# A change to a kernel

A Trainium2 kernel in Tile for eight cores. Each change is traced through the code before it is run; then its result is given, and at the end why.

## The inputs

From the reference program:

~~~python
D_MODEL = 1024
BATCH = 1
SEQ = 1024
DEPTH = 1
N_META = 16
ATTN_HEADS = 8
HEAD_DIM = D_MODEL // 16
D_ATTN = ATTN_HEADS * HEAD_DIM
CONV_GROUPS = 8
D_CONV = D_MODEL // 2
CONV_WIDTH = 3
D_MIX = D_ATTN + D_CONV
Q_BLOCK = 128
EPS = 1e-6
SPLIT_SIZES = (D_ATTN, D_ATTN, D_ATTN, ATTN_HEADS, D_ATTN, D_CONV, D_CONV, D_CONV, D_CONV)
D_IN = sum(SPLIT_SIZES)
SPLIT_POINTS = tuple(int(s) for s in np.cumsum(SPLIT_SIZES)[:-1])
kernel_name = "hymba_fox_shortconv_hybrid"
_drawn_inputs = setup_float32
def setup_float32(seed: int = 0) -> dict:
    key = jax.random.key(0)
    ks = jax.random.split(key, 10)
    f32 = jnp.float32
    x = jax.random.normal(ks[0], (BATCH, SEQ, D_MODEL), f32)
    meta = jax.random.normal(ks[1], (N_META, D_MODEL), f32)
    norm_g = 1.0 + 0.02 * jax.random.normal(ks[2], (DEPTH, D_MODEL), f32)
    w_in = jax.random.normal(ks[3], (DEPTH, D_MODEL, D_IN), f32) * D_MODEL ** -0.5
    b_f = jax.random.uniform(ks[4], (DEPTH, ATTN_HEADS), f32, minval=1.0, maxval=5.0)
    conv_w = jax.random.normal(ks[5], (DEPTH, CONV_WIDTH, D_CONV), f32) * CONV_WIDTH ** -0.5
    attn_norm_g = 1.0 + 0.02 * jax.random.normal(ks[6], (DEPTH, D_ATTN), f32)
    conv_norm_g = 1.0 + 0.02 * jax.random.normal(ks[7], (DEPTH, D_CONV), f32)
    w_out = jax.random.normal(ks[8], (DEPTH, D_MIX, D_MODEL), f32) * D_MIX ** -0.5
    final_norm_g = 1.0 + 0.02 * jax.random.normal(ks[9], (D_MODEL,), f32)
    return {"x": x, "meta": meta, "norm_g": norm_g, "w_in": w_in, "b_f": b_f,
            "conv_w": conv_w, "attn_norm_g": attn_norm_g, "conv_norm_g": conv_norm_g,
            "w_out": w_out, "final_norm_g": final_norm_g}
def setup_float32(seed=0):
    import zlib
    import numpy as np
    out = dict(_drawn_inputs(seed))
    spreads = {}
    factors = {'norm_g': 2.755, 'attn_norm_g': 7.539, 'conv_norm_g': 8.0, 'final_norm_g': 2.846}
    for name, (base, spread) in spreads.items():
        noise = np.random.default_rng([zlib.crc32(name.encode()), seed]).standard_normal(out[name].shape)
        drawn = base * np.exp(spread * noise) if base else spread * noise
        out[name] = __import__('jax').numpy.asarray(drawn.astype(out[name].dtype))
    for name, factor in factors.items():
        out[name] = (out[name] * factor).astype(out[name].dtype)
    return out
def setup_inputs():
    return {k: jnp.asarray(v).astype(jnp.bfloat16) for k, v in setup_float32(0).items()}
~~~

## The kernel

This version passes the check below.

~~~python
import numpy as np
import concourse.bass as bass
from concourse import mybir
from concourse.libnrt import PhysicalAddress, get_dma_mask_from_physical, logical_to_physical_core_id
BF = mybir.dt.bfloat16
F32 = mybir.dt.float32
ALU = mybir.AluOpType
AF = mybir.ActivationFunctionType
EPS = 1e-6
NCH = 4
CW = 256
NT = 8
def input_shard_spec():
    return {}
def _phys(arm):
    first = arm.logical - arm.logical % 8
    return [logical_to_physical_core_id(first + d, arm.node_id_4, trn_type="TRN2") for d in range(8)]
def _spread(me, phys, per):
    taken = 0
    out = [0] * 8
    order = sorted(range(8), key=lambda d: bin(get_dma_mask_from_physical(me, phys[d])).count("1"))
    for d in order:
        free = get_dma_mask_from_physical(me, phys[d]) & ~taken
        mine = [e for e in range(16) if free >> e & 1][:per]
        assert len(mine) == per
        out[d] = sum(1 << e for e in mine)
        taken |= out[d]
    return out
def _xfer(src, dst, phys, mask, sem):
    pa = PhysicalAddress.from_phys(phys)
    return bass.RemoteDMATransfer(
        dma_engine_mask=mask,
        srcs=[src],
        dsts=[bass.Dst(dst, rid=pa.rid, pnc=pa.pnc, write_sem=sem.sem)],
        alu_op=0,
    )
def kernel(tc, ins, outs):
    nc = tc.nc
    x, meta, w_in, w_out, out = ins["x"], ins["meta"], ins["w_in"], ins["w_out"], outs[0]
    nc.scalar.preload_act_table_set("natural_log_exp_and_others")
    pid = nc.sync.partition_id()
    eye = np.eye(128, dtype=np.float32)
    tri = np.triu(np.ones((128, 128), np.float32))
    far = np.triu(np.full((128, 128), 1e30, np.float32), 1)
    blk = np.zeros((128, 128), np.float32)
    blk[64:, 64:] = 1.0 / 64
    sel = (np.arange(128)[:, None] % 32 == np.arange(128)[None, :] % 32).astype(np.float32)
    eye_d = nc.inline_tensor(eye)
    consts = nc.inline_tensor(np.concatenate([tri, far, blk, sel], axis=1))
    with (
        tc.sbuf_pool(name="sb", bufs=1) as sb,
        tc.sbuf_pool(name="wk", bufs=2) as wk,
        tc.psum_pool(name="pst", bufs=2) as pst,
        tc.psum_pool(name="psp", bufs=2) as psp,
        tc.psum_pool(name="pss", bufs=2) as pss,
        tc.psum_pool(name="psm", bufs=2) as psm,
    ):
        xm = sb.tile([128, 1024], BF, name="xm")
        xc_ = [sb.tile([128, 2, 1024], BF, name=f"x{c}") for c in range(NCH)]
        W = sb.tile([128, 8, 514], BF, name="W")
        cst = sb.tile([128, 512], F32, name="cst")
        eyef = sb.tile([128, 128], F32, name="eyef")
        gn = sb.tile([128, 128], BF, name="gn")
        gcol = sb.tile([128, 8], F32, name="gcol")
        bfb = sb.tile([128, 1], BF, name="bfb")
        gv = sb.tile([128, 1], BF, name="gv")
        cw = sb.tile([128, 3], BF, name="cw")
        wo = sb.tile([128, 8, 1024], BF, name="wo")
        xr = sb.tile([128, NCH, 256], BF, name="xr")
        fg = sb.tile([128, 256], BF, name="fg")
        def ld_x(c):
            nc.sync.dma_start(out=xc_[c][:], in_=x[0, 256 * c:256 * c + 256, :].rearrange("(t p) n -> p t n", p=128))
        def ld_w(slot, base):
            nc.sync.dma_start(
                out=W[:, :, 64 * slot:64 * slot + 64],
                in_=w_in[0, :, bass.ds(pid * 64 + base, 64)].rearrange("(k p) n -> p k n", p=128),
            )
        nc.vector.memset(xm[:], 0.0)
        nc.vector.memset(gn[:], 0.0)
        nc.sync.dma_start(out=xc_[0][:, 0, :], in_=x[0, 0:128, :])
        nc.scalar.dma_start(out=xc_[0][:, 1, :], in_=x[0, 128:256, :])
        nc.scalar.dma_start(out=eyef[:], in_=eye_d[:, :])
        nc.scalar.dma_start(out=gn[0:8, :], in_=ins["norm_g"][0].rearrange("(k p) -> k p", p=128))
        nc.scalar.dma_start(out=xm[0:16, :], in_=meta[:, :])
        for slot, base in ((0, 512), (1, 2568), (2, 0), (3, 3080), (7, 1024)):
            ld_w(slot, base)
        nc.sync.dma_start(out=W[:, :, 512:513], in_=w_in[0, :, bass.ds(pid + 1536, 1)].rearrange("(k p) o -> p k o", p=128))
        nc.sync.dma_start(out=bfb[:], in_=ins["b_f"][0:1, bass.ds(pid, 1)].partition_broadcast(128).rearrange("p a o -> p (a o)"))
        nc.sync.dma_start(out=cst[:], in_=consts[:, :])
        nc.sync.dma_start(out=cw[64:128, :], in_=ins["conv_w"][0, :, bass.ds(pid * 64, 64)].rearrange("w c -> c w"))
        ld_w(6, 2056)
        ld_x(1)
        for slot, base in ((4, 1544), (5, 3592)):
            ld_w(slot, base)
        nc.sync.dma_start(out=gv[0:64, :], in_=ins["attn_norm_g"][0:1, bass.ds(pid * 64, 64)].rearrange("o c -> c o"))
        nc.sync.dma_start(out=gv[64:128, :], in_=ins["conv_norm_g"][0:1, bass.ds(pid * 64, 64)].rearrange("o c -> c o"))
        ld_x(2)
        ld_x(3)
        nc.sync.dma_start(out=wo[0:64, :, :], in_=w_out[0, 0:512, :].rearrange("(r p) n -> p r n", p=64))
        nc.sync.dma_start(out=wo[64:128, :, :], in_=w_out[0, 512:1024, :].rearrange("(r p) n -> p r n", p=64))
        for j in range(4):
            nc.sync.dma_start(
                out=xr[32 * j:32 * j + 32, :, :],
                in_=x[0, :, 256 * j:256 * j + 256].rearrange("(c r w) n -> r w c n", c=NCH, r=8)[bass.ds(pid, 1)].rearrange("o w c n -> (o w) c n"),
            )
            nc.sync.dma_start(out=fg[32 * j:32 * j + 32, :], in_=ins["final_norm_g"][256 * j:256 * j + 256].partition_broadcast(32))
        eyeb = sb.tile([128, 128], BF, name="eyeb")
        blkb = sb.tile([128, 128], BF, name="blkb")
        trib = sb.tile([128, 128], BF, name="trib")
        lfh = sb.tile([128, 9], BF, name="lfh")
        lfl = sb.tile([128, 9], BF, name="lfl")
        epsc = sb.tile([128, 1], F32, name="epsc")
        onec = sb.tile([128, 1], F32, name="onec")
        zeroc = sb.tile([128, 1], F32, name="zeroc")
        gvf = sb.tile([128, 1], F32, name="gvf")
        cwf = sb.tile([128, 3], F32, name="cwf")
        bff = sb.tile([128, 1], F32, name="bff")
        nc.vector.memset(epsc[:], EPS)
        nc.vector.memset(onec[:], 1.0)
        nc.vector.memset(zeroc[:], 0.0)
        nc.vector.tensor_copy(eyeb[:], eyef[:])
        TRI, FAR, SEL = cst[:, 0:128], cst[:, 128:256], cst[:, 384:512]
        uT = sb.tile([128, 8, 1040], BF, name="uT")
        kg = sb.tile([128, 1040], BF, name="kg")
        qz = sb.tile([128, 1024], BF, name="qz")
        pT = sb.tile([128, 1040], F32, name="pT")
        vn = sb.tile([128, 8, 64], BF, name="vn")
        vm = sb.tile([128, 64], BF, name="vm")
        lf = sb.tile([128, 9], F32, name="lf")
        cb = sb.tile([128, 1040], F32, name="cb")
        sz = sb.tile([128, 1024], BF, name="sz")
        yo2 = [sb.tile([128, 128], BF, name=f"yo{i}") for i in range(2)]
        sq2 = [sb.tile([128, CW], BF, name=f"sq{i}") for i in range(2)]
        mixs = [sb.tile([128, CW], BF, name=f"mix{c}") for c in range(NCH)]
        ma = [sb.tile([128, 8, 32], BF, name=f"ma{c}") for c in range(NCH)]
        ob = [sb.tile([128, 8, 256], BF, name=f"ob{c}") for c in range(NCH)]
        nc.gpsimd.memset(qz[:], 0.0)
        nc.gpsimd.memset(vm[:], 0.0)
        for t in yo2 + sq2:
            nc.gpsimd.memset(t[:], 0.0)
        def g_fold(eng, s0, s1):
            for k in range(8):
                e1 = 64 * s1 + (s1 == 8)
                eng.tensor_scalar(W[:, k, 64 * s0:e1], W[:, k, 64 * s0:e1], gcol[:, k:k + 1], None, ALU.mult)
        gt = psm.tile([128, 128], BF, name="gt", tag="pm")
        nc.tensor.transpose(gt[:], gn[:], eyeb[:])
        nc.vector.tensor_copy(gcol[:], gt[:, 0:8])
        def late_consts():
            nc.vector.tensor_copy(trib[:], TRI)
            nc.vector.tensor_copy(blkb[:], cst[:, 256:384])
            nc.vector.tensor_copy(gvf[:], gv[:])
            nc.vector.tensor_copy(cwf[64:128], cw[64:128])
            nc.vector.tensor_copy(bff[:], bfb[:])
        def evac_tp(dst, src, eng):
            if eng == 0:
                nc.vector.tensor_copy(dst, src)
            else:
                nc.scalar.copy(dst, src)
        def norm(srcs, sq_dve=()):
            n = len(srcs)
            ssq = wk.tile([128, 3], F32, name="ssq")
            rs = wk.tile([128, 3], F32, name="rs")
            junk = wk.tile([128, 1024], BF, name="junk")
            us = []
            for i, src in enumerate(srcs):
                if i in sq_dve:
                    junk2 = wk.tile([128, 1024], BF, name="junk2")
                    nc.vector.tensor_tensor_reduce(junk2[:], src, src, 1.0, 0.0, ALU.mult, ALU.add, ssq[:, i:i + 1])
                else:
                    nc.scalar.activation(junk[:], src, AF.Square, accum_out=ssq[:, i:i + 1])
            nc.scalar.activation(rs[:, 0:n], ssq[:, 0:n], AF.Ln, scale=1.0 / 1024, bias=epsc[:])
            nc.scalar.activation(rs[:, 0:n], rs[:, 0:n], AF.Exp, scale=-0.5)
            for i, src in enumerate(srcs):
                u = wk.tile([128, 1024], BF, name="u", bufs=5)
                nc.vector.tensor_scalar(u[:], src, rs[:, i:i + 1], None, ALU.mult)
                us.append(u)
            return us
        def transp(u, col0, ncol, eng):
            tp = pst.tile([128, 8, 128], BF, name="tp")
            for k in range(8):
                nc.tensor.transpose(tp[:, k, :], u[:, 128 * k:128 * k + 128], eyeb[:])
            evac_tp(uT[:, :, col0:col0 + ncol], tp[:, :, 0:ncol], eng)
        def project(s0, c0, n):
            ps = psp.tile([128, 272], F32, name="pj")
            for k in range(8):
                nc.tensor.matmul(ps[:, 0:n], lhsT=W[:, k, 64 * s0:64 * s0 + 128], rhs=uT[:, k, c0:c0 + n], start=k == 0, stop=k == 7)
            return ps
        H = slice(64, 128)
        st = {}
        def span(c):
            return (0, 272) if c == 0 else (16 + 256 * c, 256)
        def G1(c):
            c0, n = span(c)
            ps = project(0, c0, n)
            nc.scalar.copy(kg[:, c0:c0 + n], ps[:, 0:n])
        def G2(c):
            c0, n = span(c)
            x0 = 16 + 256 * c
            o = x0 - c0
            ps = project(2, c0, n)
            nc.scalar.activation(qz[0:64, 256 * c:256 * c + 256], ps[0:64, o:o + 256], AF.Copy, scale=-0.125)
            nc.vector.tensor_tensor(pT[H, c0:c0 + n], ps[H, 0:n], kg[H, c0:c0 + n], ALU.mult)
            t1 = wk.tile([128, CW], F32, name="t1")
            nc.vector.tensor_scalar(t1[H], pT[H, x0:x0 + 256], cwf[H, 2:3], None, ALU.mult)
            nc.vector.scalar_tensor_tensor(t1[H], pT[H, x0 - 1:x0 + 255], cwf[H, 1:2], t1[H], ALU.mult, ALU.add)
            nc.vector.scalar_tensor_tensor(t1[H], pT[H, x0 - 2:x0 + 254], cwf[H, 0:1], t1[H], ALU.mult, ALU.add)
            st["t1", c] = t1
        def V(c):
            tiles = ([-1] if c == 0 else []) + [2 * c, 2 * c + 1]
            m = len(tiles)
            ps = psp.tile([128, 272], F32, name="pj")
            for t, j in enumerate(tiles):
                c0 = 0 if j < 0 else 16 + 128 * j
                for k in range(8):
                    nc.tensor.matmul(ps[:, 65 * t:65 * t + 65], lhsT=uT[:, k, c0:c0 + 128], rhs=W[:, k, 448:513], start=k == 0, stop=k == 7)
            p3 = ps[:, 0:65 * m].rearrange("p (t n) -> p t n", n=65)
            if c == 0:
                nc.vector.tensor_copy(vm[0:16, :], ps[0:16, 0:64])
            nc.vector.tensor_copy(vn[:, 2 * c:2 * c + 2, :], p3[:, m - 2:m, 0:64])
            z = wk.tile([128, 3], F32, name="fz")
            a = wk.tile([128, 3], F32, name="fa")
            mn = wk.tile([128, 3], F32, name="fm")
            nc.vector.tensor_scalar(z[:, 0:m].unsqueeze(2), p3[:, :, 64:65], bff[:], None, ALU.add)
            nc.vector.tensor_scalar(mn[:, 0:m], z[:, 0:m], 0.0, None, ALU.min)
            nc.vector.scalar_tensor_tensor(a[:, 0:m], mn[:, 0:m], 2.0, z[:, 0:m], ALU.mult, ALU.subtract)
            nc.scalar.activation(a[:, 0:m], a[:, 0:m], AF.Exp)
            nc.scalar.activation(a[:, 0:m], a[:, 0:m], AF.Ln, bias=onec[:])
            l0 = tiles[0] + 1
            nc.vector.tensor_tensor(lf[:, l0:l0 + m], mn[:, 0:m], a[:, 0:m], ALU.subtract)
            nc.vector.tensor_copy(lfh[:, l0:l0 + m], lf[:, l0:l0 + m])
            nc.vector.tensor_tensor(lfl[:, l0:l0 + m], lf[:, l0:l0 + m], lfh[:, l0:l0 + m], ALU.subtract)
        def CS(c):
            for j in ([-1] if c == 0 else []) + [2 * c, 2 * c + 1]:
                c0, n = (0, 16) if j < 0 else (16 + 128 * j, 128)
                ps = psm.tile([128, 256], F32, name="pm", tag="pm")
                nc.tensor.matmul(ps[:, 0:n], lhsT=lfh[:, j + 1:j + 2].broadcast_to([128, 128]), rhs=trib[:, 0:n], start=True, stop=False)
                nc.tensor.matmul(ps[:, 0:n], lhsT=lfl[:, j + 1:j + 2].broadcast_to([128, 128]), rhs=trib[:, 0:n], start=False, stop=True)
                prev = zeroc[:] if j < 0 else cb[:, c0 - 1:c0]
                nc.vector.tensor_scalar(cb[:, c0:c0 + n], ps[:, 0:n], prev, None, ALU.add)
                if j >= 0:
                    cm = wk.tile([128, 128], F32, name="cm", bufs=3)
                    nc.gpsimd.tensor_tensor(cm[:], cb[:, c0:c0 + n], FAR, ALU.add)
                    st["cm", j] = cm
        def Gb(c):
            x0 = 16 + 256 * c
            y = wk.tile([128, CW], F32, name="y")
            ps = project(5, x0, 256)
            nc.vector.tensor_tensor(y[H], ps[H, 0:256], st["t1", c][H], ALU.mult)
            sq = sq2[c % 2]
            nc.gpsimd.tensor_tensor(sq[H], y[H], y[H], ALU.mult)
            st["y", c] = y
        def Gz(c):
            x0 = 16 + 256 * c
            ps = project(4, x0, 256)
            e = wk.tile([128, CW], F32, name="e")
            nc.scalar.activation(e[:], ps[:, 0:256], AF.Exp, scale=-1.0)
            nc.scalar.activation(e[:], e[:], AF.Ln, bias=onec[:])
            nc.scalar.activation(e[:], e[:], AF.Exp, scale=-1.0)
            nc.vector.scalar_tensor_tensor(sz[:, 256 * c:256 * c + 256], ps[:, 0:256], gvf[:], e[:], ALU.mult, ALU.mult)
        def BLK(c):
            y = st["y", c]
            pm = psm.tile([128, 256], F32, name="pm", tag="pm")
            nc.tensor.matmul(pm[:], lhsT=blkb[:], rhs=sq2[c % 2][:], start=True, stop=True)
            r = wk.tile([128, CW], F32, name="r")
            nc.scalar.activation(r[H], pm[H], AF.Ln, bias=epsc[H])
            nc.scalar.activation(r[H], r[H], AF.Exp, scale=-0.5)
            nc.gpsimd.tensor_tensor(y[H], y[H], r[H], ALU.mult)
            nc.gpsimd.tensor_tensor(mixs[c][H, :], y[H], sz[H, 256 * c:256 * c + 256], ALU.mult)
        def S_segs(i):
            d0 = 16 + 128 * i
            if d0 <= 384:
                return [(0, d0 + 128, True)]
            h = 384 if d0 < 800 else 464
            if d0 - h + 128 <= 512:
                return [(0, h, False), (h, d0 + 128 - h, True)]
            return [(0, h, False), (h, d0 - h, False), (d0, 128, True)]
        def S(i, part=None):
            nx = 128 * i
            d0 = 16 + nx
            segs = S_segs(i)
            if part is None or part == 0:
                st["sp", i] = wk.tile([128, 1040], F32, name="sp", bufs=3)
                st["mt", i] = wk.tile([128, 4], F32, name="mt", bufs=4)
                st["mi", i] = (3.0e38, 0)
            for a0, w, has_d in (segs if part is None else segs[part:part + 1]):
                sp, mt = st["sp", i], st["mt", i]
                mx, s = st["mi", i]
                Sp = pss.tile([128, 512], F32, name="S")
                nc.tensor.matmul(Sp[:, 0:w], lhsT=qz[:, nx:nx + 128], rhs=kg[:, a0:a0 + w], start=True, stop=True)
                wf = w - 128 if has_d else w
                if wf:
                    nc.vector.tensor_tensor_reduce(sp[:, a0:a0 + wf], Sp[:, 0:wf], cb[:, a0:a0 + wf], 1.0, mx, ALU.add, ALU.min, mt[:, s:s + 1])
                    mx, s = mt[:, s:s + 1], s + 1
                if has_d:
                    nc.vector.tensor_tensor_reduce(sp[:, d0:d0 + 128], Sp[:, wf:w], st["cm", i][:], 1.0, mx, ALU.add, ALU.min, mt[:, s:s + 1])
                    mx, s = mt[:, s:s + 1], s + 1
                    n = d0 + 128
                    P = wk.tile([128, 1040], BF, name="P", bufs=3)
                    l = wk.tile([128, 1], F32, name="l", bufs=4)
                    nc.scalar.activation(P[:, 0:n], sp[:, 0:n], AF.Exp, scale=-1.0, bias=mx, accum_out=l[:])
                    l2 = wk.tile([128, 1], F32, name="l2", bufs=4)
                    nc.vector.tensor_scalar(l2[:], l[:], l[:], EPS, ALU.mult, ALU.mult)
                    st["P", i], st["l2", i] = P, l2
                st["mi", i] = (mx, s)
        def TP(i, eng):
            P = st["P", i]
            PT = wk.tile([128, 9, 128], BF, name="PT", bufs=3)
            nb_ = i + 2
            cuts = [0, nb_] if nb_ <= 4 else [0, nb_ // 2, nb_]
            for x, (b0, b1) in enumerate(zip(cuts[:-1], cuts[1:])):
                tp = pst.tile([128, 8, 128], BF, name="tp")
                for b in range(b0, b1):
                    s0 = 0 if b == 0 else 16 + 128 * (b - 1)
                    nc.tensor.transpose(tp[:, b - b0, :], P[:, s0:s0 + 128], eyeb[:])
                evac_tp(PT[:, b0:b1, :], tp[:, 0:b1 - b0, :], (eng + x) % 2)
            st["PT", i] = PT
        def O(i):
            PT = st["PT", i]
            nb_ = i + 2
            o = psm.tile([128, 256], F32, name="O", tag="pm")
            for b in range(nb_):
                nc.tensor.matmul(o[:, 0:64], lhsT=PT[:, b, :], rhs=vm[:] if b == 0 else vn[:, b - 1, :], start=b == 0, stop=b == nb_ - 1)
            ss = wk.tile([128, 1], F32, name="ss")
            jk = wk.tile([128, 64], BF, name="jk")
            nc.scalar.activation(jk[:], o[:, 0:64], AF.Square, scale=0.125, accum_out=ss[:])
            nc.scalar.activation(ss[:], ss[:], AF.Ln, bias=st["l2", i][:])
            nc.scalar.activation(ss[:], ss[:], AF.Exp, scale=-0.5)
            nc.vector.tensor_scalar(yo2[i % 2][:, 0:64], o[:, 0:64], ss[:], None, ALU.mult)
        def TY(i):
            ty = psm.tile([128, 128], BF, name="ty", tag="pm")
            nc.tensor.transpose(ty[:], yo2[i % 2][:], eyeb[:])
            c, h = i // 2, i % 2
            nc.vector.tensor_tensor(mixs[c][0:64, 128 * h:128 * h + 128], ty[0:64, :], sz[0:64, 128 * i:128 * i + 128], ALU.mult)
        def T(c, us):
            for t in range(2):
                transp(us[t], 16 + 256 * c + 128 * t, 128, t)
        PE = mybir.EngineType.PE
        with tc.manual_schedule(engines={PE}):
            u0 = norm([xc_[0][:, 0, :], xc_[0][:, 1, :]], sq_dve=(1,))
            T(0, u0)
            um = norm([xm[:]])
            transp(um[0], 0, 16, 0)
            g_fold(nc.vector, 0, 2)
            G1(0)
            g_fold(nc.vector, 2, 4)
            g_fold(nc.vector, 7, 8)
            late_consts()
            u1 = norm([xc_[1][:, 0, :], xc_[1][:, 1, :]])
            G2(0)
            V(0)
            g_fold(nc.vector, 4, 7)
            T(1, u1)
            Gb(0)
            CS(0)
        for t in ob:
            nc.gpsimd.memset(t[:], 0.0)
        with tc.collective(replica_groups=[list(range(8))], shared_outs=[t[:] for t in ma + ob], sems=2 * NCH) as cc:
            def exchange(c):
                for arm in tc.SwitchCoreId([mybir.EngineType.Pool], n=512):
                    rank, phys = arm.logical % 8, _phys(arm)
                    me = phys[rank]
                    mk = _spread(me, phys, 2)
                    cc.remote_dma_fused([
                        _xfer(mixs[c][:, 32 * d:32 * d + 32], ma[c][:, rank, :], phys[d], mk[d], cc.sems[c])
                        for d in range(8)])
                cc.wait_inc(cc.sems[c], 16, acquire=[ma[c][:]], expected_ns=2500)
            def finish(c):
                po = psm.tile([128, 256], F32, name="po", tag="pm")
                for k in range(8):
                    for j in range(4):
                        nc.tensor.matmul(po[32 * j:32 * j + 32, :], lhsT=ma[c][:, k, :], rhs=wo[:, k, 256 * j:256 * j + 256],
                                         start=k == 0, stop=k == 7, tile_position=(0, 32 * j))
                h = wk.tile([128, 256], F32, name="h")
                jh = wk.tile([128, 256], BF, name="jh")
                sh = wk.tile([128, 1], F32, name="sh")
                og = wk.tile([128, 256], BF, name="og")
                nc.vector.tensor_tensor(h[:], po[:], xr[:, c, :], ALU.add)
                nc.scalar.activation(jh[:], h[:], AF.Square, accum_out=sh[:])
                pm = psm.tile([128, 256], F32, name="pm", tag="pm")
                nc.tensor.matmul(pm[:, 0:1], lhsT=SEL, rhs=sh[:], start=True, stop=True)
                nc.scalar.activation(sh[:], pm[:, 0:1], AF.Ln, scale=1.0 / 1024, bias=epsc[:])
                nc.scalar.activation(sh[:], sh[:], AF.Exp, scale=-0.5)
                nc.vector.scalar_tensor_tensor(og[:], h[:], sh[:], fg[:], ALU.mult, ALU.mult)
                for arm in tc.SwitchCoreId([mybir.EngineType.Pool], n=512):
                    rank, phys = arm.logical % 8, _phys(arm)
                    m = get_dma_mask_from_physical(phys[rank], phys[0])
                    cc.remote_dma_fused([_xfer(og[:], ob[c][:, rank, :], phys[0], m, cc.sems[NCH + c])])
                    if rank == 0:
                        n = sum(bin(get_dma_mask_from_physical(p, phys[0])).count("1") for p in phys)
                        cc.wait_inc(cc.sems[NCH + c], n, acquire=[ob[c][:]])
                for j in range(4):
                    nc.sync.dma_start(
                        out=out[0, 256 * c:256 * c + 256, 256 * j:256 * j + 256].rearrange("(r w) n -> w r n", r=8),
                        in_=ob[c][32 * j:32 * j + 32, :, :])
            with tc.manual_schedule(engines={PE}):
                u2 = norm([xc_[2][:, 0, :], xc_[2][:, 1, :]])
                Gz(0)
                BLK(0)
                S(0)
                S(1)
                G1(1)
                TP(0, 0)
                G2(1)
                TP(1, 1)
                O(0)
                T(2, u2)
                O(1)
                TY(0)
                V(1)
                TY(1)
                exchange(0)
                u3 = norm([xc_[3][:, 0, :], xc_[3][:, 1, :]])
                Gb(1)
                CS(1)
                Gz(1)
                BLK(1)
                S(2)
                S(3)
                G1(2)
                TP(2, 0)
                G2(2)
                TP(3, 0)
                O(2)
                T(3, u3)
                O(3)
                TY(2)
                V(2)
                TY(3)
                exchange(1)
                Gb(2)
                CS(2)
                Gz(2)
                BLK(2)
                S(4)
                S(5)
                G1(3)
                TP(4, 0)
                G2(3)
                O(4)
                TP(5, 0)
                V(3)
                TY(4)
                O(5)
                Gb(3)
                TY(5)
                exchange(2)
                CS(3)
                Gz(3)
                BLK(3)
                S(6)
                finish(0)
                S(7)
                TP(6, 0)
                finish(1)
                TP(7, 0)
                O(6)
                O(7)
                TY(6)
                TY(7)
                exchange(3)
                finish(2)
                finish(3)
~~~

## The check

Each version is built for the chip and then run in the instruction-level simulator with its race detector on. The run must end, and the outputs must be finite and agree with the reference within bounds. A version can fail by a data race, a semaphore race, a deadlock, NaN or inf, wrong values, a read of memory that it has not written, or a refusal by the build. The simulator fills memory that was never written with NaN and refuses most reads of bytes that still belong to an earlier tile. Tile gives a tile its slot at its first write; tiles of one tag take their slots in the order in which the code first writes them, while other ready work may be reordered; a deadlock over slots is found when the kernel is built.

## Change 1, to the kernel above

~~~diff
--- before.py
+++ after.py
@@ -85,12 +85,12 @@
         for slot, base in ((0, 512), (1, 2568), (2, 0), (3, 3080), (7, 1024)):
             ld_w(slot, base)
         nc.sync.dma_start(out=W[:, :, 512:513], in_=w_in[0, :, bass.ds(pid + 1536, 1)].rearrange("(k p) o -> p k o", p=128))
+        ld_x(1)
+        nc.sync.dma_start(out=cst[:], in_=consts[:, :])
         nc.sync.dma_start(out=bfb[:], in_=ins["b_f"][0:1, bass.ds(pid, 1)].partition_broadcast(128).rearrange("p a o -> p (a o)"))
-        nc.sync.dma_start(out=cst[:], in_=consts[:, :])
         nc.sync.dma_start(out=cw[64:128, :], in_=ins["conv_w"][0, :, bass.ds(pid * 64, 64)].rearrange("w c -> c w"))
         ld_w(6, 2056)
-        ld_x(1)
-        for slot, base in ((4, 1544), (5, 3592)):
+        for slot, base in ((5, 3592), (4, 1544)):
             ld_w(slot, base)
         nc.sync.dma_start(out=gv[0:64, :], in_=ins["attn_norm_g"][0:1, bass.ds(pid * 64, 64)].rearrange("o c -> c o"))
         nc.sync.dma_start(out=gv[64:128, :], in_=ins["conv_norm_g"][0:1, bass.ds(pid * 64, 64)].rearrange("o c -> c o"))
@@ -142,9 +142,10 @@
             for k in range(8):
                 e1 = 64 * s1 + (s1 == 8)
                 eng.tensor_scalar(W[:, k, 64 * s0:e1], W[:, k, 64 * s0:e1], gcol[:, k:k + 1], None, ALU.mult)
-        gt = psm.tile([128, 128], BF, name="gt", tag="pm")
-        nc.tensor.transpose(gt[:], gn[:], eyeb[:])
-        nc.vector.tensor_copy(gcol[:], gt[:, 0:8])
+        def gcol_make():
+            gt = psm.tile([128, 128], BF, name="gt", tag="pm")
+            nc.tensor.transpose(gt[:], gn[:], eyeb[:])
+            nc.vector.tensor_copy(gcol[:], gt[:, 0:8])
         def late_consts():
             nc.vector.tensor_copy(trib[:], TRI)
             nc.vector.tensor_copy(blkb[:], cst[:, 256:384])
@@ -175,6 +176,18 @@
                 nc.vector.tensor_scalar(u[:], src, rs[:, i:i + 1], None, ALU.mult)
                 us.append(u)
             return us
+        def norm_fast(src):
+            pa = wk.tile([128, 2], F32, name="pa")
+            rs = wk.tile([128, 1], F32, name="rsf")
+            junk = wk.tile([128, 1024], BF, name="junk")
+            junk2 = wk.tile([128, 1024], BF, name="junk2")
+            nc.vector.tensor_tensor_reduce(junk2[:, 0:512], src[:, 512:1024], src[:, 512:1024], 1.0 / 1024, EPS, ALU.mult, ALU.add, pa[:, 1:2])
+            nc.scalar.activation(junk[:, 0:512], src[:, 0:512], AF.Square, accum_out=pa[:, 0:1])
+            nc.scalar.activation(rs[:], pa[:, 0:1], AF.Ln, scale=1.0 / 1024, bias=pa[:, 1:2])
+            nc.scalar.activation(rs[:], rs[:], AF.Exp, scale=-0.5)
+            u = wk.tile([128, 1024], BF, name="u", bufs=5)
+            nc.vector.tensor_scalar(u[:], src, rs[:], None, ALU.mult)
+            return u
         def transp(u, col0, ncol, eng):
             tp = pst.tile([128, 8, 128], BF, name="tp")
             for k in range(8):
@@ -336,22 +349,25 @@
                 transp(us[t], 16 + 256 * c + 128 * t, 128, t)
         PE = mybir.EngineType.PE
         with tc.manual_schedule(engines={PE}):
-            u0 = norm([xc_[0][:, 0, :], xc_[0][:, 1, :]], sq_dve=(1,))
+            u0 = [norm_fast(xc_[0][:, 0, :]), norm_fast(xc_[0][:, 1, :])]
             T(0, u0)
+            gcol_make()
             um = norm([xm[:]])
             transp(um[0], 0, 16, 0)
             g_fold(nc.vector, 0, 2)
             G1(0)
             g_fold(nc.vector, 2, 4)
+            G2(0)
             g_fold(nc.vector, 7, 8)
             late_consts()
+            V(0)
             u1 = norm([xc_[1][:, 0, :], xc_[1][:, 1, :]])
-            G2(0)
-            V(0)
-            g_fold(nc.vector, 4, 7)
             T(1, u1)
+            g_fold(nc.vector, 5, 7)
             Gb(0)
             CS(0)
+            g_fold(nc.vector, 4, 5)
+            Gz(0)
         for t in ob:
             nc.gpsimd.memset(t[:], 0.0)
         with tc.collective(replica_groups=[list(range(8))], shared_outs=[t[:] for t in ma + ob], sems=2 * NCH) as cc:
@@ -376,6 +392,9 @@
                 og = wk.tile([128, 256], BF, name="og")
                 nc.vector.tensor_tensor(h[:], po[:], xr[:, c, :], ALU.add)
                 nc.scalar.activation(jh[:], h[:], AF.Square, accum_out=sh[:])
+                st["fin", c] = (h, sh, og)
+            def finish2(c):
+                h, sh, og = st["fin", c]
                 pm = psm.tile([128, 256], F32, name="pm", tag="pm")
                 nc.tensor.matmul(pm[:, 0:1], lhsT=SEL, rhs=sh[:], start=True, stop=True)
                 nc.scalar.activation(sh[:], pm[:, 0:1], AF.Ln, scale=1.0 / 1024, bias=epsc[:])
@@ -393,70 +412,46 @@
                         out=out[0, 256 * c:256 * c + 256, 256 * j:256 * j + 256].rearrange("(r w) n -> w r n", r=8),
                         in_=ob[c][32 * j:32 * j + 32, :, :])
             with tc.manual_schedule(engines={PE}):
-                u2 = norm([xc_[2][:, 0, :], xc_[2][:, 1, :]])
-                Gz(0)
-                BLK(0)
                 S(0)
                 S(1)
-                G1(1)
-                TP(0, 0)
-                G2(1)
-                TP(1, 1)
-                O(0)
-                T(2, u2)
-                O(1)
-                TY(0)
-                V(1)
-                TY(1)
-                exchange(0)
-                u3 = norm([xc_[3][:, 0, :], xc_[3][:, 1, :]])
-                Gb(1)
-                CS(1)
-                Gz(1)
-                BLK(1)
-                S(2)
-                S(3)
-                G1(2)
-                TP(2, 0)
-                G2(2)
-                TP(3, 0)
-                O(2)
-                T(3, u3)
-                O(3)
-                TY(2)
-                V(2)
-                TY(3)
-                exchange(1)
-                Gb(2)
-                CS(2)
-                Gz(2)
-                BLK(2)
-                S(4)
-                S(5)
-                G1(3)
-                TP(4, 0)
-                G2(3)
-                O(4)
-                TP(5, 0)
-                V(3)
-                TY(4)
-                O(5)
-                Gb(3)
-                TY(5)
-                exchange(2)
-                CS(3)
-                Gz(3)
-                BLK(3)
-                S(6)
-                finish(0)
-                S(7)
+                BLK(0)
+                u2 = norm([xc_[2][:, 0, :], xc_[2][:, 1, :]])
+                us = {2: u2}
+                for c in range(1, NCH):
+                    a, b = 2 * c - 2, 2 * c - 1
+                    V(c)
+                    G1(c)
+                    TP(a, 0)
+                    G2(c)
+                    TP(b, 0)
+                    O(a)
+                    Gb(c)
+                    O(b)
+                    CS(c)
+                    if c + 1 < NCH:
+                        T(c + 1, us[c + 1])
+                    else:
+                        finish(0)
+                    if c + 2 < NCH:
+                        us[c + 2] = norm([xc_[c + 2][:, 0, :], xc_[c + 2][:, 1, :]])
+                    TY(a)
+                    S(a + 2)
+                    Gz(c)
+                    TY(b)
+                    exchange(c - 1)
+                    S(b + 2)
+                    BLK(c)
+                finish(1)
+                finish2(0)
                 TP(6, 0)
-                finish(1)
+                finish2(1)
                 TP(7, 0)
                 O(6)
+                finish(2)
                 O(7)
                 TY(6)
+                finish2(2)
                 TY(7)
                 exchange(3)
-                finish(2)
                 finish(3)
+                finish2(3)
~~~

### Trace

1. Inventory, hunk by hunk, in the diff's order.
 - Loads: `ld_x(1)` moves earlier on the sync queue, `cst` now stands ahead of `bfb`, and slots 5 and 4 swap. The destinations do not change.
 - `gcol_make` wraps the `gt` transpose (psm, tag "pm") and the write of `gcol`.
 - `norm_fast` is new. It uses wk tags `pa`, `rsf`, `junk`, `junk2`, `u`.
 - Prologue: `norm_fast` twice, then `T(0)`, `gcol_make`, `um`, folds and `G1(0)`. `G2(0)` now stands between `g_fold(2,4)` and `g_fold(7,8)`. `late_consts()` and `V(0)` follow. Folds 5..7 and 4..5 are split, and `Gz(0)` joins the prologue.
 - `finish` is cut at `st["fin", c]`, and the new `finish2` takes the rest.
 - The main sequence becomes a loop over c = 1..3 with a tail.

2. Loads. Does any reader depend on queue order? Every destination is a Tile tile, so each reader gets a dependency on the write itself. `W[:, :, 64 * slot:64 * slot + 64]` names disjoint columns for each slot. Swapping slots 5 and 4 changes arrival time only.

3. `gcol_make`. Is `gcol` written before its first read? The call comes after `T(0, u0)`, and the first reader is `g_fold(nc.vector, 0, 2)`, after `um`. The operands `gn` (memset, then DMA) and `eyeb` (copy of `eyef`) are written above. The first `g_fold` comes after the copy, which closes this.

4. `norm_fast` arithmetic and operands. The vector reduction covers columns 512..1023 with scale 1/1024 and start value `EPS`. Going by how S passes `1.0, mx`, `pa[:, 1:2]` = sum2/1024 + EPS. The activation computes Ln(sum1/1024 + `pa[:, 1:2]`), and the Exp with scale -0.5 then gives the inverse root. Both halves are covered once. The bias is a [128,1] SBUF operand, which the Trainium skill's ScalarE page lists as legal. The two writers of `pa` touch columns 1 and 0, and the Ln reads both after both writes. `junk` and `junk2` are only output sinks. This agrees with the old norm.

5. Prologue order, with the constants followed by name. `late_consts` is the only place that writes these five tiles: `trib`, `blkb`, `gvf`, `cwf`, `bff`. The line for `cwf` is `nc.vector.tensor_copy(cwf[64:128], cw[64:128])`. Which calls read them, and where do they stand now?
 - `G1(0)`: reads `W` and `uT`, writes `kg`. None of the five.
 - `G2(0)`: `nc.vector.tensor_scalar(t1[H], pT[H, x0:x0 + 256], cwf[H, 2:3], None, ALU.mult)`, then two `scalar_tensor_tensor` with `cwf[H, 1:2]` and `cwf[H, 0:1]`. It reads `cwf` three times.
 - `V(0)`: reads `bff`, after `late_consts`.
 - `CS(0)`: reads `trib`, after it.
 - `Gz(0)`: reads `gvf`, after it.
 - `BLK(0)`: reads `blkb`, after it.

6. `G2(0)` in numbers. c = 0 gives c0 = 0, n = 272, x0 = 16, o = 16. `project(2, 0, 272)` reads W columns 128..255, which are slots 2 and 3, folded just before. `pT[64:128, 0:272]` is written, then `t1` needs `cwf[64:128, 2:3]`. At that point in the code, was any instruction traced that writes `cwf`? The tile is created by `cwf = sb.tile([128, 3], F32, name="cwf")`, and no memset names it; the memsets cover `epsc`, `onec`, `zeroc` and others. The DMA writes `cw`, a different BF tile. The copy into `cwf` is traced only later, inside `late_consts()`, after `g_fold(nc.vector, 7, 8)`.

7. Can the scheduler rescue it? Dependencies are taken from the order of tracing. A read traced before the write makes the later copy a write after read, so the copy is held behind the three readers. Reordering ready work cannot place the copy first. The removed order had `late_consts()` before `G2(0)`, which gave the read-after-write edge; that edge is now gone. So `t1` of chunk 0 multiplies `pT` by bytes that nothing has written, on every schedule. A `cwf` read before its first write also has no slot given by a write yet. Whether the builder objects or the simulator meets its NaN is not shown by the printed lines, but the event is the same: a read of memory never written.

8. Remaining folds. `project(5)` in `Gb(0)` covers columns 320..447 (slots 5, 6), folded by `g_fold(5, 7)`. `project(4)` in `Gz(0)` covers 256..383 (slots 4, 5), with 4 folded by `g_fold(4, 5)` and 5 already done. `V(0)` reads 448..512, folded by `g_fold(7, 8)` with e1 = 513. Every column is folded once and before use.

9. `u` slots (5). u0 takes two, um one, u1 two. u2 waits for the slots of u0, free after the evacuated `T(0)`. At c = 1 `us[3]` needs the slots of um and u1[0], whose transposes stand earlier in PE order. No cycle.

10. Loop trips. At c = 1: `V(1)`, `G1(1)`, `TP(0)`, `G2(1)`, `TP(1)`, `O(0)`, `Gb(1)`, `O(1)`, `CS(1)`, `T(2)`, the `norm` for `us[3]`, `TY(0)`, `S(2)`, `Gz(1)`, `TY(1)`, `exchange(0)`, `S(3)`, `BLK(1)`. `S(2)` needs `kg`, `qz` and `cm` 2, all produced earlier. `mixs[0]` has its upper half from `BLK(0)` and its lower half from `TY(0)`, `TY(1)`. At c = 2 the pattern shifts by two: `cm` 4 and 5 take slots of earlier `cm` tiles whose S calls have passed (three slots). At c = 3 `finish(0)` follows `exchange(0)` by two trips, and `S(6)`, `S(7)` close the loop.

11. `finish`/`finish2` slots. `h`, `sh`, `og` have two each. The order is finish 1, finish2 0, finish2 1, finish 2, finish2 2, finish 3, finish2 3, with finish 0 earlier. `finish(2)` takes the slots of chunk 0, whose readers in `finish2(0)` come before. `exchange(2)` is in trip 3, before `finish(2)`; `exchange(3)` comes before `finish(3)`. No wait points forward.

12. Weighing. The only fault found is `cwf`, read by `G2(0)` before `late_consts()` writes it. It is certain, since the traced order fixes it. NaN through `t1`, `y` and `mixs[0]` would be its consequence, met later. The forecast is a failure at the read of never-written memory.

Verdict before the run: it reads memory that it has not written, or goes out of bounds (chance of passing: 3 in 100).

### Result

The version read memory that it had not written, or went out of bounds.

~~~text
concourse.bass_interp.WorkerFailure: Worker process crashed during simulation: 1 (exit code 1), 2 (exit code 1), 3 (exit code 1), 4 (exit code 1), 5 (exit code 1), 6 (exit code 1), 7 (exit code 1), 8 (exit code 1)
Worker 1 raised RuntimeError: Attempt to read data for sbuf tensor cwf_176 (id: 31) accessed memory that's uninitialized
(The other workers' errors are in this exception's `raised`, and on stderr.)
~~~

## Trying a fix

Steps 6 and 7 of the trace found this fault: `cwf_176` in the message is the tile `cwf` that `G2(0)` reads. The message's numbers 1 to 8 are the workers, all crashed; only worker 1's error text is printed, and `id: 31` labels the tensor.

~~~diff
--- before.py
+++ after.py
@@ -151,5 +151,4 @@
             nc.vector.tensor_copy(blkb[:], cst[:, 256:384])
             nc.vector.tensor_copy(gvf[:], gv[:])
-            nc.vector.tensor_copy(cwf[64:128], cw[64:128])
             nc.vector.tensor_copy(bff[:], bfb[:])
         def evac_tp(dst, src, eng):
@@ -358,4 +357,5 @@
             G1(0)
             g_fold(nc.vector, 2, 4)
+            nc.vector.tensor_copy(cwf[64:128], cw[64:128])
             G2(0)
             g_fold(nc.vector, 7, 8)
~~~

The copy into `cwf` now precedes the three reads in `G2(0)`, on the same partitions 64 to 127. The other four constants keep their place before their readers. No tile or slot is added, and `cw` was already loaded. What remains is a fault that the first one hid: the scaled sum in `norm_fast`, or an order in the new loop. The slot counts recounted there close, so a pass is likely. Chance of passing: 88 in 100.

The patched version passed the check.

The check found no further fault behind the read of `cwf`; a chip run was not made. The patch cures the fault: the three reads now wait for the copy. It keeps `late_consts()`, with its other four copies, after `g_fold(nc.vector, 7, 8)`, and `G2(0)` in its new place. The convolution in `G2(0)` again waits until `cw` has arrived, as it did before the change. Calling the whole of `late_consts()` before `G2(0)` is another place to mend.

## Why change 1 failed

Tile takes dependencies in traced order, and the check's text rules out a read of unwritten bytes; a copy traced after its readers is only a write that waits for them. Before the change, `late_consts()` stood ahead of `G2(0)`, so the same reads depended on the same copy.

A chip would be harmed (not run): by the code, chunk 0's convolution would be scaled by whatever bytes partitions 64 to 127 of `cwf` held.

The trace in hindsight. The forecast before the failing run was right. Step 5 decided it by listing the five tiles that `late_consts` writes against the calls now in front of it; step 6 confirmed that no other line writes `cwf`, and step 7 that reordering cannot help.

One slip: step 10 says "`S(6)`, `S(7)` close the loop", but the call `BLK(3)` follows `S(7)` and ends the trip. The verdict does not rest on it.

Step 7 left open "Whether the builder objects or the simulator meets its NaN". The result settles that: the build went through and the simulator refused the read itself, so the later NaN of step 12 was not reached. Step 12 found no second fault, and the patched version passed.

To carry over. When a call is moved ahead of a helper that prepares constants, list every tile the helper writes and check each against the moved call's reads; Tile orders a read after a write only if the write is traced first.
